# A change to a kernel

A Trainium2 kernel in Tile. Each change is traced through the code before it is run; then its result is given, and at the end why.

## The inputs

From the reference program:

~~~python
D_MODEL = 2048
BATCH = 1
SEQ = 256
DEPTH = 1
HEAD_DIM = 64
A_HEADS = 16
A_KV_HEADS = 2
WINDOW = 128
BLOCK = 128
B_HEADS = 16
KV_RANK = 256
IDX_HEADS = 16
IDX_DIM = 64
TOPK_MAX = 256
NUM_BUCKETS = 32
MAX_DISTANCE = 128
D_FF = 5632
CONV_WIDTH = 3
EPS = 1e-6
NEG_INF = -1e30
IDX_SCALE = IDX_DIM ** -0.5 * IDX_HEADS ** -0.5
MIX_WIDTH = (A_HEADS + B_HEADS) * HEAD_DIM
A_Q = A_HEADS * HEAD_DIM
A_KV = A_KV_HEADS * HEAD_DIM
B_Q = B_HEADS * HEAD_DIM
I_Q = IDX_HEADS * IDX_DIM
IN_WIDTH = A_Q + 2 * A_KV + B_Q + KV_RANK + I_Q + IDX_DIM + IDX_HEADS
SPLIT_POINTS = (
    A_Q,
    A_Q + A_KV,
    A_Q + 2 * A_KV,
    A_Q + 2 * A_KV + B_Q,
    A_Q + 2 * A_KV + B_Q + KV_RANK,
    A_Q + 2 * A_KV + B_Q + KV_RANK + I_Q,
    A_Q + 2 * A_KV + B_Q + KV_RANK + I_Q + IDX_DIM,
)
DEPTH_2 = 2
N_A_LAYERS = DEPTH_2 // 2
N_B_LAYERS = DEPTH_2 - N_A_LAYERS
GM_WIDTH = 2 * D_MODEL
GM_GROUPS = 16
GM_GROUP_DIM = GM_WIDTH // GM_GROUPS
CHUNK = 128
N_HEADS = 16
def setup_inputs(seed=0):
    out = dict(first_inputs(seed))
    for name, value in second_inputs(seed + 1).items():
        if name != "x":
            out[name + "_2"] = value
    return out
def setup_inputs(seed=0):
    import zlib
    import numpy as np
    out = dict(_drawn_inputs(seed))
    spreads = {}
    factors = {'norm_attn': 4.13,
     'attn_sinks': 8.0,
     'kv_norm': 8.0,
     'norm_ffn': 4.026,
     'conv_b': 6.727,
     'norm_final': 2.774,
     'ada_b_2': 3.715,
     'norm_g_2': 8.0,
     'a_ln_g_2': 8.0,
     'a_ln_b_2': 8.0,
     'a_b_s_2': 3.934,
     'kv_ada_b_2': 8.0,
     'kv_norm_g_2': 21.92,
     'kv_g_kva_2': 24.38,
     'kv_g_kn_2': 26.513,
     'kv_g_kr_2': 31.123,
     'b_g_qa_2': 8.0,
     'b_g_qn_2': 26.022,
     'b_g_qr_2': 33.134}
    for name, (base, spread) in spreads.items():
        noise = np.random.default_rng([zlib.crc32(name.encode()), seed]).standard_normal(out[name].shape)
        drawn = base * np.exp(spread * noise) if base else spread * noise
        out[name] = __import__('jax').numpy.asarray(drawn.astype(out[name].dtype))
    for name, factor in factors.items():
        out[name] = (out[name] * factor).astype(out[name].dtype)
    return out
~~~

## The kernel

This version passes the check below. Parts that the changes do not touch are left out, as marked.

~~~python
import math
from contextlib import ExitStack
import numpy as np
import concourse.bacc as bacc
import concourse.bass as bass
import concourse.tile as tile
from concourse import mybir
from concourse.bass_utils import run_bass_kernel_spmd
F32 = mybir.dt.float32
F32R = mybir.dt.float32r
BF16 = mybir.dt.bfloat16
I32 = mybir.dt.int32
AF = mybir.ActivationFunctionType
OP = mybir.AluOpType
AX = mybir.AxisListType
PSUM = bass.MemoryType.PSUM
DRAM = bass.MemoryType.DRAM
P = 128
T = 256
D = 2048
DB = D // P
FF = 5632
GW = 4096
EPS = 1e-6
NEG = -1e30
LOW = -3e38
QF = 11
QG = 8
SLOT = 520
LO = SLOT - T
SLOTS = 36
BUFS = {"t": 9, "pT": 5, "s": 3}
NRAW, NW = 5, 5
WOB = (0, 2)
NPRE, NMID, NF, NG = 3, 2, 6, 5
RP, RWA, RWB, RF, RG, RM = 1.8, 1.25, 1.25, 0.82, 0.5, 0.6
WA = 1024 + 256 + 128 + 128 + 80
LATE = (0, 200, 200)
PAIRS = [(j, 8 + j) for j in range(8)]
COLS = ["sc1", "g1"]
MODS = ["sc1", "sh1", "g1", "sc2", "sh2", "g2", "shA", "scA", "gA", "kvsh", "kvsc", "shB", "scB", "gB"]
def _blocks(w):
    k, n = w.shape
    return w.reshape(k // P, P, n // P, P).transpose(2, 1, 0, 3)
def _cols(v):
    return v.reshape(-1, P).T
def _layout(a):
    c = np.ascontiguousarray
    m = {}
    x = a["x"][0]
# ... lines 51 to 53 left out
    def col(w, j):
        return w[..., j * D:(j + 1) * D]
    def at(m_, a_, k_):
        return {"sh1": col(m_, 0), "sc1": col(m_, 1), "g1": col(m_, 2), "sh2": col(m_, 3),
                "sc2": col(m_, 4), "g2": col(m_, 5), "shA": col(a_[0], 0), "scA": col(a_[0], 1),
                "gA": col(a_[0], 2), "kvsh": col(k_, 0), "kvsc": col(k_, 1), "shB": col(a_[1], 0),
                "scB": col(a_[1], 1), "gB": col(a_[1], 2)}
    ws, bs = at(wm, wa, wk), at(bm, ba, bk)
# ... lines 62 to 66 left out
    def vec(name, v):
        nonlocal at_
        v = _cols(v)
        off[name] = at_
        at_ += v.shape[1]
        parts.append(v)
# ... lines 73 to 131 left out
def _constants():
# ... lines 133 to 158 left out
    k["cosT"] = np.tile(cos.T, (4, 1))
    k["sinT"] = np.tile(sin.T, (4, 1))
    k["cs"] = np.concatenate([cos.reshape(2, P, 32), sin.reshape(2, P, 32)], 2).transpose(1, 0, 2).reshape(P, 128)
    return {n_: np.ascontiguousarray(v) for n_, v in k.items()}
def _turned(ap):
    return _two(ap)[:, :, ::-1]
def _two(ap):
    return ap.rearrange("p (a b) -> p a b", a=2)
class Build:
    def __init__(self, ctx, nc, tc, ap, off, out):
        self.ctx, self.nc, self.tc, self.ap, self.off, self.out = ctx, nc, tc, ap, off, out
        pool = lambda name, **kw: ctx.enter_context(tc.tile_pool(name=name, **kw))
        self.con = pool("con", bufs=1)
        self.wp = pool("wp", bufs=4)
        self.tp = pool("tp", bufs=2)
        self.ab = pool("ab", bufs=SLOTS)
# ... lines 175 to 180 left out
    def bank(self):
        return self.ps.tile([P, 512], F32, name="bank", tag="bank")
    def tmp(self, tag="t", shape=(P, T), dt=F32, bufs=None):
        return self.tp.tile(list(shape), dt, name=tag, tag=tag, bufs=BUFS.get(tag, bufs))
    def act(self):
        return self.ab.tile([P, SLOT], F32R, name="act", tag="ab")
    def pair(self):
        return self.ab.tile([P, 2, T], F32, name="pair", tag="ab")
    def vec(self, name, j=0, n=1):
        o = self.off[name] + j
        return self.vecs[:, o:o + n]
    def load_const(self, name):
        src = self.ap[name]
        t = self.con.tile(list(src.shape), F32, name="k_" + name)
        self.nc.sync.dma_start(t, src)
        return t
    def evac(self, out, in_, scale=1.0, which=None):
        if which is None:
            self.flip ^= 1
            which = self.flip
        if which:
            self.nc.scalar.activation(out, in_, AF.Copy, scale=scale)
        elif scale == 1.0:
            self.nc.vector.tensor_copy(out, in_)
        else:
            self.nc.vector.tensor_scalar(out, in_, scale, None, op0=OP.mult)
    def split(self, src, turned=False):
        ab = self.act()
        hi, lo = ab[:, :T], ab[:, LO:]
        if turned:
            hi, lo, src = _turned(hi), _turned(lo), _two(src)
        self.nc.scalar.activation(hi, src, AF.Copy)
        self.nc.vector.tensor_sub(lo, src, hi.bitcast(F32))
        return ab
    def rsqrt(self, ss, n, scale, more=None):
        nc = self.nc
        x = self.tmp("rs_x", (P, n))
        if more is None:
            nc.vector.tensor_scalar(x, ss, scale, EPS, op0=OP.mult, op1=OP.add)
        else:
            nc.vector.scalar_tensor_tensor(x, ss, scale, more, op0=OP.mult, op1=OP.add)
        h = self.tmp("rs_h", (P, n), I32)
# ... lines 223 to 235 left out
    def diagonal(self, r):
        diag = self.tmp("t", (P, 2, P))
        for tb in range(2):
            self.chain = self.nc.vector.tensor_scalar(diag[:, tb], self.ident, r[:, tb:tb + 1], None, op0=OP.mult).ins
        return diag
    def row(self, diag):
        ps = self.bank()
        self.nc.tensor.matmul(ps[:, :T], self.ones, diag.rearrange("p a b -> p (a b)"), start=True, stop=True)
        out = self.tmp("row", (P, T), bufs=2)
        self.nc.scalar.copy(out, ps[:, :T])
        return out
    def token_sums(self, acc, n=P):
        ps = self.bank()
        for tb in range(2):
            self.nc.tensor.matmul(ps[:, tb:tb + 1], acc[:n, tb * P:(tb + 1) * P], self.ones[:n, :1],
                                  start=True, stop=True)
        return ps[:, :2]
    def add_square(self, acc, src, first, scale=1.0):
        if first:
            self.nc.scalar.activation(acc, src, AF.Square, scale=scale)
        else:
            sq = self.tmp()[:src.shape[0]]
            self.nc.scalar.activation(sq, src, AF.Square, scale=scale)
            self.nc.vector.tensor_add(acc, acc, sq)
    def load(self, src, n=2048):
        raw = self.wp.tile([P, 2048], F32, name="raw", tag="raw", bufs=NRAW)
        self.nc.sync.dma_start(raw[:, :n], src)
        return raw
    def parts(self, raw, lo, hi):
        nc, n = self.nc, hi - lo
        h = self.wp.tile([P, 1024], F32R, name="wh", tag="wh", bufs=NW)
        l = self.wp.tile([P, 1024], F32R, name="wl", tag="wl", bufs=NW)
        nc.scalar.activation(h[:, :n], raw[:, lo:hi], AF.Copy)
        nc.vector.tensor_sub(l[:, :n], raw[:, lo:hi], h[:, :n].bitcast(F32))
        return h, l
    def product(self, ps, hl, xs, first=True, last=True, width=P, ext=0):
        mm = self.nc.tensor.matmul
        h, l = hl
        n = T + ext
        for k, x in enumerate(xs):
            s = slice(k * width, (k + 1) * width)
            mm(ps[:, :n], h[:, s], x[:, :n], start=first and k == 0, stop=False)
            mm(ps[:, :T], h[:, s], x[:, LO:], start=False, stop=False)
            mm(ps[:, :n], l[:, s], x[:, :n], start=False, stop=last and k == len(xs) - 1)
    def weights(self, src, kt, rate):
        raw = self.load(src, kt * P)
        hl = [self.parts(raw, k * P, min(k + 8, kt) * P) for k in range(0, kt, 8)]
        self.step(rate)
        return hl
    def multiplied(self, hl, xs, ext=0):
        ps = self.bank()
        for i, part in enumerate(hl):
            self.product(ps, part, xs[8 * i:8 * i + 8], i == 0, i == len(hl) - 1, ext=ext)
        return ps
    def block(self, src, xs, rate, ext=0):
        return self.multiplied(self.weights(src, len(xs), rate), xs, ext)
    def opening(self, src, n, sums, roots, rest):
        w = [self.weights(src(i), DB, 0) for i in range(NPRE)]
        out = [self.multiplied(w[0], self.xg, 2)]
        diag = self.diagonal(roots(sums()))
        out += [self.multiplied(w[i], self.xg, 2) for i in range(1, NMID)]
        R = self.row(diag)
        out += [self.multiplied(w[i], self.xg, 2) for i in range(NMID, NPRE)]
        with self.tc.issue_after(self.chain):
            rest(0, R)
            for i in range(NPRE, n):
                out.append(self.block(src(i), self.xg, 0, 2))
                rest(i - 2, R)
        return out, R
    def half_blocks(self, src, xs, rate, whole=None, between=None):
        raw = self.load(src)
        out = []
        for e in range(2):
            ps = self.bank()
            if whole is None:
                self.product(ps, self.parts(raw, e * 1024, e * 1024 + 1024), xs)
            else:
                for k, x in enumerate(whole):
                    self.nc.tensor.matmul(ps[:, :T], raw[:, e * 1024 + k * P:e * 1024 + k * P + P], x,
# ... lines 315 to 320 left out
    def token_product(self, banks, hl, xs, width, k0, kt):
        mm = self.nc.tensor.matmul
        h, l = hl
        for kk, x in enumerate(xs):
            s = slice(kk * width, (kk + 1) * width)
            k = k0 + kk
            for tb in range(2):
                xh, xl = x[:, tb * P:(tb + 1) * P], x[:, LO + tb * P:LO + (tb + 1) * P]
                ps = banks[tb][:, :width]
                mm(ps, xh, h[:, s], start=k == 0, stop=False)
                mm(ps, xh, l[:, s], start=False, stop=False)
                mm(ps, xl, h[:, s], start=False, stop=k == kt - 1)
    def token_block(self, srcs, xs, width, rate):
        banks = [self.bank(), self.bank()]
        k = 0
        for src in srcs:
            raw = self.load(src, 4 * width)
            for j in range(2):
                hl = self.parts(raw, j * 2 * width, (j + 1) * 2 * width)
                self.token_product(banks, hl, xs[k:k + 2], width, k, len(xs))
                k += 2
            self.step(rate)
        return banks
    def mod_tile(self, name):
        if name not in self.mod:
            self.mod[name] = [self.con.tile([P, DB], F32, name="m_" + name), 0]
        return self.mod[name][0]
    def condition(self, src):
# ... lines 349 to 351 left out
        self.c_all = self.wp.tile([P, D], F32, name="c_all", tag="c_all", bufs=1)
        if src == "c_row":
            self.nc.sync.dma_start(self.c_all[:1], self.ap[src])
            for q in range(4):
                s = slice(q * 512, q * 512 + 512)
                ps = self.bank()
                self.nc.tensor.matmul(ps, self.ones[:1], self.c_all[:1, s], start=True, stop=True)
                self.nc.scalar.activation(self.c_all[:, s], ps, AF.Silu)
        else:
            self.nc.sync.dma_start(self.c_all, self.ap[src].to_broadcast((P, D)))
            self.nc.scalar.activation(self.c_all, self.c_all, AF.Silu)
    def mod_part(self, name, j):
        i = MODS.index(name)
        self.condition("c_row" if i < 6 else "c2_row")
        raw = self.wp.tile([P, D], F32, name="mraw", tag="raw", bufs=NRAW)
        self.nc.sync.dma_start(raw, self.ap["wmods"][i, j])
        out = self.mod_tile(name)
        with self.tc.high_priority(offset=-self.late):
            self.nc.vector.tensor_tensor_reduce(out=raw, in0=raw, in1=self.c_all, scale=1.0,
                                                scalar=self.vec("b_" + name, j), op0=OP.mult, op1=OP.add,
                                                accum_out=out[:, j:j + 1])
        self.mod[name][1] += 1
    def mod_cols(self, name, q):
        nc = self.nc
        bank = self.bank()
# ... lines 377 to 384 left out
        line = self.tmp()
# ... lines 386 to 407 left out
    def step(self, rate):
        self.credit += rate
        while self.credit >= 1.0:
            self.credit -= 1.0
            next(self.bg, None)
    def need(self, name):
        while name not in self.mod or self.mod[name][1] < DB:
            next(self.bg)
        return self.mod[name][0]
    def gain(self, g, sc, name):
        out = self.con.tile([P, sc.shape[1]], F32, name=name)
        self.nc.vector.scalar_tensor_tensor(out, sc, 1.0, g, op0=OP.add, op1=OP.mult)
        return out
    def modulated(self, R, gain, shift, blocks, whole=None):
        xs = []
        for a in blocks:
            t = self.tmp()
            self.nc.vector.tensor_mul(t, self.X[:, a], R)
            if whole is None:
                f = self.tmp()
            else:
                if a % 2 == 0:
                    two = self.pair()
                f = two[:, a % 2]
                whole.append(f)
            self.nc.scalar.activation(f, t, AF.Identity, bias=shift[:, a:a + 1], scale=gain[:, a:a + 1])
            xs.append(self.split(f))
        return xs
    def scaled(self, b, gain):
        ab = self.act()
        g = gain[:, b:b + 1]
        self.nc.scalar.activation(ab[:, :T], self.X[:, b], AF.Copy, scale=g)
        self.nc.vector.scalar_tensor_tensor(ab[:, LO:], self.X[:, b], g, ab[:, :T].bitcast(F32),
                                            op0=OP.mult, op1=OP.subtract)
        return ab
    def shifts(self, xs, shift):
        nc = self.nc
        hl = self.tmp("shift", (P, DB, 2), F32R, bufs=1)
        nc.scalar.activation(hl[:, :, 0], shift, AF.Copy)
        nc.vector.tensor_sub(hl[:, :, 1], shift, hl[:, :, 0].bitcast(F32))
        for a in range(DB):
            nc.scalar.activation(xs[a][:, T:T + 2], hl[:, a].bitcast(F32), AF.Copy)
    def finish(self, out, ps, R, func):
        nc = self.nc
        b = self.tmp("fin", (P, 1), bufs=4)
        nc.vector.tensor_reduce(b, ps[:, T:T + 2], axis=AX.X, op=OP.add)
        t = self.tmp()
        nc.vector.tensor_mul(t, ps[:, :T], R)
        nc.scalar.activation(out, t, func, bias=b)
    def norm_root(self, blocks, feats):
        acc = self.tmp("nacc", bufs=1)
        for i, b in enumerate(blocks):
            self.add_square(acc[:b.shape[0]], b, i == 0)
        return self.rsqrt(self.token_sums(acc, blocks[0].shape[0]), 2, 1.0 / feats)
    def normed(self, blocks, root, gain):
        R = self.row(self.diagonal(root))
        xs = []
        for i, b in enumerate(blocks):
            f = self.tmp()
            self.nc.vector.scalar_tensor_tensor(f, b, gain[:, i:i + 1], R, op0=OP.mult, op1=OP.mult)
            xs.append(self.split(f))
        return xs
    def residual(self, b, ps, gate):
        self.nc.vector.scalar_tensor_tensor(self.X[:, b], ps[:, :T], gate[:, b:b + 1], self.X[:, b],
                                            op0=OP.mult, op1=OP.add)
# ... lines 473 to 486 left out
    def transposed(self, src, which=1):
        ps = self.bank()
        for i in range(3):
            self.nc.tensor.transpose(ps[:, i * P:(i + 1) * P], src[:, i * P:(i + 1) * P], self.ident)
        out = self.tmp("pT", (P, 384))
        self.evac(out, ps[:, :384], which=which)
        return out
    def values(self, ps, pT, v0, v1):
        mm = self.nc.tensor.matmul
        mm(ps[:, :T], v0, pT[:, :T], start=True, stop=False)
        mm(ps[:, P:T], v1, pT[:, T:3 * P], start=False, stop=True)
    def attend(self, heads, q, kk, vv, h0, step, mask, sinks, whole):
        nc = self.nc
        bias = self.pair()
        src = self.bias[h0:h0 + 1, :]
        nc.sync.dma_start(bias, bass.AP(tensor=src.tensor, offset=src.offset, ap=[[1, P], [step * 384, 2], [1, T]]))
        s = self.tmp("s", (P, 2, 384))
        m = self.tmp("a_m", (P, 2, 2))
        for r, ps in enumerate(self.scores(q, kk, mask)):
            for i, (o, n, b) in enumerate(((0, P, P), (P, T, 0))):
                nc.vector.tensor_tensor_reduce(
                    out=s[:, r, o:o + n], in0=ps[:, o:o + n], in1=bias[:, r, b:b + n], scale=1.0,
                    scalar=LOW if sinks is None else sinks[:, heads[r]:heads[r] + 1],
                    op0=OP.add, op1=OP.max, accum_out=m[:, r, i:i + 1])
        nm = self.tmp("a_nm", (P, 2, 2))
        nc.vector.tensor_scalar(nm, m, -1.0, None, op0=OP.mult)
        sums = self.tmp("a_s", (P, 2, 2))
        for r in range(2):
            for i, (o, n) in enumerate(((0, P), (P, T))):
                nc.scalar.activation(s[:, r, o:o + n], s[:, r, o:o + n], AF.Exp, bias=nm[:, r, i:i + 1],
                                     scale=1.0, accum_out=sums[:, r, i:i + 1])
        if sinks is not None:
            es = self.tmp("a_es", (P, 2, 2))
            for r in range(2):
                nc.scalar.activation(es[:, r], nm[:, r], AF.Exp, bias=sinks[:, heads[r]:heads[r] + 1], scale=1.0)
            t = self.tmp("a_t", (P, 2, 2))
            nc.vector.tensor_add(t, sums, es)
# ... lines 524 to 531 left out
        yield
        ps_o = self.bank()
        mm = nc.tensor.matmul
        for r in range(2):
            mm(ps_o[r * 64:r * 64 + 64, :T], vv(r, 0), pTs[r][:, :T], start=True, stop=False)
        for r in range(2):
            mm(ps_o[r * 64:r * 64 + 64, P:T], vv(r, 1), pTs[r][:, T:3 * P], start=False, stop=True)
        if whole is not None:
            self.nc.scalar.copy(_turned(whole), _two(ps_o[:, :T]))
        yield self.split(ps_o[:, :T], turned=True)
    def setup(self):
        nc = self.nc
        self.vecs = self.load_const("vecs")
        self.ones = self.con.tile([P, P], F32, name="ones")
        nc.vector.memset(self.ones, 1.0)
        self.cact = self.con.tile([P, DB, 32], F32, name="cact")
# ... lines 548 to 550 left out
        self.X = self.con.tile([P, DB, T], F32, name="X")
        self.acc = self.con.tile([P, T], F32, name="ssacc")
# ... lines 553 to 555 left out
        for e in range(2):
            nc.sync.dma_start(self.X[:, 8 * e:8 * e + 8], self.ap["xT"][:, 8 * e:8 * e + 8])
            sq = self.wp.tile([P, 8, T], F32, name="sq8", tag="raw", bufs=NRAW)
            nc.scalar.activation(sq, self.X[:, 8 * e:8 * e + 8], AF.Square)
            acc = self.acc if e == 0 else self.tmp()
            nc.vector.tensor_reduce(acc, sq.rearrange("p a t -> p t a"), axis=AX.X, op=OP.add)
        nc.vector.tensor_add(self.acc, self.acc, acc)
# ... lines 563 to 568 left out
        self.identb = self.con.tile([P, P], BF16, name="identb")
        nc.vector.tensor_copy(self.identb, self.ident)
    def tables(self, pool):
        nc = self.nc
        self.causal = pool.tile([P, 384], F32, name="causal")
        nc.sync.dma_start(self.causal, self.ap["causal"])
        self.sinks = pool.tile([P, 16], F32, name="sinks")
        nc.sync.dma_start(self.sinks, self.ap["sinks"].to_broadcast((P, 16)))
        onehot, bneg, rel = (self.tmp("pT", (32, n)) for n in (384, 384, 32))
        for t, n in ((onehot, "onehot"), (bneg, "bneg"), (rel, "rel_bias")):
            nc.sync.dma_start(t, self.ap[n])
        ps = self.bank()
        nc.tensor.matmul(ps[:32, :384], rel, onehot, start=True, stop=True)
        bt = self.tmp("pT", (32, 384))
        nc.vector.tensor_add(bt, ps[:32, :384], bneg)
        self.bias = self.dr.tile([32, 384], F32, name="bias")
        nc.sync.dma_start(self.bias, bt)
    def first_attention(self):
        nc, ap = self.nc, self.ap
        with self.tc.tile_pool(name="pa", bufs=1, reuse_waits="tile") as pool:
            isc = 64 ** -0.5 * 16 ** -0.5
            rate = RP
            gain = self.con.tile([P, DB], F32, name="gg1")
            xs = []
            def modulated(blocks):
                s = slice(blocks[0], blocks[-1] + 1)
                nc.vector.scalar_tensor_tensor(gain[:, s], self.mod_tile("sc1")[:, s], 1.0,
                                               self.vec("norm_attn", blocks[0], len(blocks)), op0=OP.add, op1=OP.mult)
                xs.extend(self.modulated(self.R, gain, self.mod_tile("sh1"), blocks))
            sums = [self.bank() for _ in range(7)]
            def tile_of(k):
                raw = self.load(ap["w_a"][k], WA)
                x = xs[k]
                hl = [self.parts(raw, 0, 1024), self.parts(raw, 1024, WA)]
                for i in (12, *range(12)):
                    h, l = hl[i // 8]
                    n = 80 if i == 12 else P
                    s = slice(i % 8 * P, i % 8 * P + n)
                    ps = sums[i // 2][:n, i % 2 * T:i % 2 * T + T]
                    mm = nc.tensor.matmul
                    mm(ps, h[:, s], x[:, :T], start=k == 0 and i % 2 == 0, stop=False)
                    mm(ps, h[:, s], x[:, LO:], start=False, stop=False)
                    mm(ps, l[:, s], x[:, :T], start=False, stop=k == DB - 1 and (i % 2 == 1 or i == 12))
            modulated(range(2))
            for q in range(8):
                if q < 7:
                    a = self.mod_cols("sc1", q + 1)
                    next(a)
                    self.mod_part("sh1", 2 * q + 2)
                tile_of(2 * q)
                if q < 7:
                    next(a)
                    next(a, None)
                    self.mod_part("sh1", 2 * q + 3)
                    modulated(range(2 * q + 2, 2 * q + 4))
                tile_of(2 * q + 1)
                if q == 5:
                    self.tables(pool)
            keys = self.pair()
            kiT = keys[:, 0]
            ps = sums[6]
            nc.scalar.copy(kiT[:64], ps[:64, :T])
            nc.scalar.copy(kiT[64:], ps[:64, :T])
            wiT = self.tmp("t", (16, T))
            nc.scalar.activation(_turned(wiT), _two(ps[64:80, :T]), AF.Copy, scale=isc)
            def taken(i, turned):
                out = self.pair()
                o, ps = out.rearrange("p e t -> p (e t)"), sums[i]
                if turned:
                    o, ps = (z.rearrange("p (a b) -> p a b", a=4) for z in (o, ps))
                    o = o[:, :, ::-1]
                nc.scalar.copy(o, ps)
                return out
            qis = [taken(i, True) for i in range(4)]
            kv = taken(5, False)
            ckv = taken(4, False)
            ps = self.bank()
            wi = pool.tile([P, 2, 16], F32, name="wi")
            for tb in range(2):
# ... lines 648 to 650 left out
            def query(n, between=None):
                if n % 2 == 0:
                    q_pairs.append(self.pair())
                ps = self.bank()
                hl = self.weights(ap["w_q"][n], DB, rate)
                self.product(ps, hl[0], xs[:8], True, False)
                if between is not None:
                    between()
                self.product(ps, hl[1], xs[8:], False, True)
                nc.scalar.activation(_turned(q_pairs[n // 2][:, n % 2]), _two(ps[:, :T]), AF.Copy, scale=0.125)
            idx = pool.tile([P, 384], F32, name="idx")
            def index(i, qi):
                for e in range(2):
                    for r, ps in enumerate(self.scores(qi[:, e], kiT)):
                        d = self.tmp("pT", (P, 384))
                        nc.scalar.activation(d, ps[:, :384], AF.Relu)
                        h = 4 * i + 2 * e + r
                        for b, (o, n) in enumerate(((0, P), (P, T))):
                            src = self.causal if h == 0 else idx
                            nc.vector.scalar_tensor_tensor(idx[:, o:o + n], d[:, o:o + n], wi[:, b, h:h + 1],
                                                           src[:, o:o + n], op0=OP.mult, op1=OP.add)
            va = pool.tile([P, 2, P], F32, name="va")
            ps = self.bank()
            for tb in range(2):
                nc.tensor.transpose(ps[:, tb * P:(tb + 1) * P], kv[:, 1, tb * P:(tb + 1) * P], self.ident)
            nc.scalar.copy(va, _two(ps[:, :T]))
            work = [idx, pool.tile([P, 384], F32, name="idx2")]
            def top(rnd):
                a, b = work[rnd % 2], work[1 - rnd % 2]
                for o, n in ((0, P), (P, T)):
                    t = self.tmp("top", (P, 8), bufs=4)
                    nc.vector.max(out=t, in_=a[:, o:o + n])
                    nc.vector.match_replace(out=b[:, o:o + n], in_to_replace=t, in_values=a[:, o:o + n],
                                            imm_value=LOW)
            vh, mix, mix_b, kh = [], [], [], []
            pairs = []
            def whole(j):
                if j % 2 == 0:
                    two = self.pair()
                    pairs.extend((two[:, 0], two[:, 1]))
                return pairs[len(pairs) - 2 + j % 2]
            def first(j):
                g = self.attend(PAIRS[j], q_pairs[j // 2][:, j % 2], kv[:, 0], lambda r, tb: va[:, tb, r * 64:r * 64 + 64],
                                j, 8, None, self.sinks, None)
                next(g)
                return g
            def second(j):
                g = self.attend((2 * j, 2 * j + 1), q_pairs[4 + j // 2][:, j % 2], kh[j // 2][:, j % 2],
                                lambda r, tb: vh[j // 2][:, tb, (j % 2) * P + r * 64:(j % 2) * P + r * 64 + 64],
                                16 + 2 * j, 1, penb, None, whole(j))
                next(g)
                return g
            def values():
                raw = self.load(ap["w_uv"])
                hl = [self.parts(raw, k * 1024, k * 1024 + 1024) for k in range(2)]
                vh.extend(self.pair() for _ in range(4))
                for cb in range(2):
                    s = slice(cb * 512, cb * 512 + 512)
                    banks = [self.bank(), self.bank()]
                    for k in range(2):
                        self.token_product(banks, [x[:, s] for x in hl[k]], cs[k:k + 1], 512, k, 2)
                    for tb in range(2):
                        for e in range(2):
                            self.evac(vh[2 * cb + e][:, tb], banks[tb][:, e * T:e * T + T], which=1)
            def keys_of(half):
                raw = self.load(ap["w_uk"][:, half * 1024:half * 1024 + 1024], 1024)
                hl = self.parts(raw, 0, 1024)
                for i in range(2):
                    kh.append(self.pair())
                    for e in range(2):
                        ps = self.bank()
                        o = (2 * i + e) * T
                        self.product(ps, [x[:, o:o + T] for x in hl], cs)
                        self.evac(kh[-1][:, e], ps[:, :T], which=1)
            gens = []
            for n in range(16):
# ... lines 727 to 739 left out
                if n == 8:
                    pen = work[1]
                    nc.vector.tensor_scalar(pen, idx, LOW / 2, NEG, op0=OP.is_gt, op1=OP.mult)
                    penb = pool.tile([P, 384], BF16, name="penb")
# ... lines 744 to 762 left out
        xg = []
# ... lines 764 to 769 left out
        self.gg, self.xg = gg, xg
    def ffn(self):
# ... lines 772 to 802 left out
        xg = []
        self.acc2 = self.tmp("nacc", bufs=1)
        for q in range(4):
            g2 = self.need("g2")
            if q == 3:
                gA = self.gain(self.vec("nA", 0, DB), self.need("scA"), "ggA0")
                gg = self.con.tile([P, DB], F32, name="ggA")
# ... lines 810 to 818 left out
        self.gg, self.xg = gg, xg
    def gmlp(self):
# ... lines 821 to 823 left out
        with self.tc.tile_pool(name="pg", bufs=1, reuse_waits="tile") as pool:
# ... lines 825 to 827 left out
            def roots(sums):
                s1e = self.tmp("g_s", (P, 2), bufs=1)
                nc.vector.tensor_scalar(s1e, sums[0], EPS / D, EPS * EPS, op0=OP.mult, op1=OP.add)
                return self.rsqrt(sums[1], 2, 1.0 / D, s1e)
            def sums():
                both.extend((self.token_sums(self.acc), self.token_sums(self.acc2)))
                return both
# ... lines 835 to 841 left out
            def gelu_u(q, e, hl=None):
                pu = self.multiplied(hl or self.weights(ap["w_u"][q * QG + e], DB, rate), xs)
                nc.scalar.activation(um[q][e // 2][:, e % 2], pu[:, :T], AF.Gelu_apprx_tanh)
            v = {}
            st = pool.tile([P, 2, 8, 6], F32, name="st")
            for cg in range(8):
                banks = self.token_block([ap["w_v"][cg, kc] for kc in range(4)], xs, 512, rate)
                for tb in range(2):
                    v[tb, cg] = self.ab.tile([P, 512], F32, name="v", tag="ab")
# ... lines 851 to 857 left out
            ag = pool.tile([P, 2, 2], F32, name="ag")
# ... lines 859 to 871 left out
            def gates(q):
                n = QG // 2
                wst = pool.tile([P, n, P], F32, name="wst", tag="wst", bufs=2)
# ... lines 875 to 877 left out
                bs = pool.tile([P, n, P], F32, name="bs", tag="bs")
# ... lines 879 to 882 left out
                for e in range(QG):
# ... lines 884 to 888 left out
                    if e % 2 == 0:
                        pb = self.bank()
                        nc.tensor.matmul(pb[:, :P], self.ones, wst[:, g], start=True, stop=True)
                    pw = self.bank()
                    for n_ in range(2):
                        nc.tensor.matmul(pw[:, n_ * P:n_ * P + P], v[n_, cb // 4][:, cb % 4 * P:cb % 4 * P + P], wst[:, g],
                                         start=True, stop=True)
                    wb = self.tmp("t", (P, P))
                    nc.vector.scalar_tensor_tensor(wb, pb[:, :P], self.vec("lnb", cb), bs[:, g], op0=OP.mult, op1=OP.add)
# ... lines 898 to 902 left out
            mixing = gates(0)
            xg = []
            for q in range(4):
                ys = []
# ... lines 907 to 921 left out
                for b2 in range(8):
                    for e, ps in enumerate(self.half_blocks(ap["w_ao"][q, b2], ys, 0 if q == 3 else rate)):
                        b = 2 * b2 + e
                        self.residual(b, ps, gA)
                        if q == 3:
                            xg.append(self.scaled(b, gg))
                            self.add_square(self.acc, self.X[:, b], b == 0)
            self.xg = xg
    def head_roots(self, src, n, width):
        nc = self.nc
        ss = self.tmp("hn_s", (P, 2, n))
        for tb in range(2):
            sq = self.ab.tile([P, n * width], F32, name="sq", tag="ab")
            nc.scalar.activation(sq, src(tb), AF.Square)
            nc.vector.tensor_reduce(ss[:, tb], sq.rearrange("p (a b) -> p a b", a=n), axis=AX.X, op=OP.add)
        return self.rsqrt(ss.rearrange("p a b -> p (a b)"), 2 * n, 1.0 / width)
    def mla(self):
# ... lines 939 to 941 left out
        with self.tc.tile_pool(name="pm", bufs=1, reuse_waits="tile") as pool:
            kvsh = self.need("kvsh")
            self.shifts(self.xg, kvsh)
            shB = self.need("shB")
            gB = self.gain(self.vec("nB", 0, DB), self.need("scB"), "ggB")
            xs = []
            first, R = self.opening(lambda i: ap["w_dkv"][i], 5, lambda: self.token_sums(self.acc),
                                    lambda ss: self.rsqrt(ss, 2, 1.0 / D),
                                    lambda i, R: xs.extend(self.modulated(R, gB, shB, range(8 * i, min(DB, 8 * i + 8)))))
            two = [self.pair(), self.pair()]
            raw_c = [two[i // 2][:, i % 2] for i in range(4)]
            for i in range(4):
                self.finish(raw_c[i], first[i], R, AF.Identity)
            kr = self.pair()[:, 0]
            self.finish(kr, first[4], R, AF.Identity)
            two = [self.pair(), self.pair()]
            raw_q = [two[i // 2][:, i % 2] for i in range(4)]
            for i in range(4):
                self.evac(raw_q[i], self.block(ap["w_bin"][i], xs, rate)[:, :T])
                if i == 0:
                    root_c = self.norm_root(raw_c, 512)
                if i == 1:
                    ck = self.normed(raw_c, root_c, self.vec("kva", 0, 4))
                if i == 2:
                    root_k = self.norm_root([kr[:64]], 64)
            zs = {}
            def gate(i):
                if i % 2 == 0:
                    zs[i // 2] = self.pair()
                ps = self.block(ap["w_bin"][4 + i], xs, rate)
                nc.scalar.activation(zs[i // 2][:, i % 2], ps[:, :T], AF.Silu)
            def fill(n):
                for _ in range(n):
                    next(more, None)
            def gates():
                for i in range(16):
                    gate(i)
                    yield
            more = gates()
            fill(1)
            root_q = self.norm_root(raw_q, 512)
            Rk = self.row(self.diagonal(root_k))
            fill(1)
            trib = pool.tile([P, P], BF16, name="trib")
            tri = self.tmp("t", (P, P))
            nc.sync.dma_start(tri, ap["tri"])
            nc.vector.tensor_copy(trib, tri)
            kn = self.tmp()
            nc.vector.scalar_tensor_tensor(kn, kr, self.vec("gkr"), Rk, op0=OP.mult, op1=OP.mult)
            rot, cosT, sinT = (self.tmp("t", (P, n)) for n in (P, T, T))
            for t, n in ((rot, "rot"), (cosT, "cosT"), (sinT, "sinT")):
                nc.sync.dma_start(t, ap[n])
            ps = self.bank()
            mm(ps[:, :T], rot, kn, start=True, stop=True)
            t1 = self.tmp()
            nc.vector.tensor_mul(t1, ps[:, :T], sinT)
            nc.vector.tensor_mul(kn, kn, cosT)
            krT = pool.tile([P, T], F32, name="krT")
            nc.vector.tensor_add(krT, t1, kn)
            cq = self.normed(raw_q, root_q, self.vec("gqa", 0, 4))
            cs = self.tmp("t", (P, 2, 64))
            nc.sync.dma_start(cs.rearrange("p a b -> p (a b)"), ap["cs"])
            g = self.tmp("t", (P, 64))
            nc.sync.dma_start(g, ap["g_qr"].to_broadcast((P, 64)))
            rc = pool.tile([P, 2, 64], F32, name="rc")
            rsn = pool.tile([P, 2, 64], F32, name="rsn")
            for tb in range(2):
                for s in range(2):
                    nc.vector.tensor_mul(rc[:, tb, s * 32:s * 32 + 32], cs[:, tb, :32], g[:, s * 32:s * 32 + 32])
                nc.vector.scalar_tensor_tensor(rsn[:, tb, :32], cs[:, tb, 32:], -1.0, g[:, 32:], op0=OP.mult, op1=OP.mult)
                nc.vector.tensor_mul(rsn[:, tb, 32:], cs[:, tb, 32:], g[:, :32])
            def keys(c4):
                banks = self.token_block([ap["w_ukv"][c4]], ck, 512, rate)
                rn = self.head_roots(lambda tb: banks[tb], 4, P)
                kk = self.wp.tile([P, 2, 4, P], F32, name="kk", tag="c_all", bufs=1)
                for tb in range(2):
                    nc.vector.tensor_mul(kk[:, tb], banks[tb].rearrange("p (a b) -> p a b", a=4),
                                         rn[:, tb * 4:tb * 4 + 4].unsqueeze(2).to_broadcast([P, 4, P]))
                yield
                kT = [self.pair(), self.pair()]
                for tb in range(2):
                    ps = self.bank()
                    for h in range(4):
                        nc.tensor.transpose(ps[:, h * P:(h + 1) * P], kk[:, tb, h], self.ident)
                    for half in range(2):
                        nc.scalar.activation(kT[half][:, :, tb * P:(tb + 1) * P], _two(ps[:, half * T:half * T + T]),
                                             AF.Copy, scale=self.vec("gkn"))
                yield kT
            def values(c4):
                banks = self.token_block([ap["w_ukv"][4 + c4]], ck, 512, rate)
                vv = [self.pair(), self.pair()]
                for tb in range(2):
                    for half in range(2):
                        self.evac(vv[half][:, tb], banks[tb][:, half * T:half * T + T])
                return vv
            scale = (128 + 64) ** -0.5
            def queries(g):
                banks = self.token_block([ap["w_uq"][g]], cq, 384, rate)
                rn = self.head_roots(lambda tb: banks[tb][:, :T], 2, P)
                rr = self.head_roots(lambda tb: banks[tb][:, T:384], 2, 64)
                both = []
                for tb in range(2):
                    qn = self.tmp("pT", (P, 384))
                    both.append(qn)
                    nc.vector.tensor_mul(_two(qn[:, :T]), _two(banks[tb][:, :T]),
                                         rn[:, tb * 2:tb * 2 + 2].unsqueeze(2).to_broadcast([P, 2, P]))
                    x = self.tmp("t", (P, 2, 64))
                    nc.vector.tensor_mul(x, _two(banks[tb][:, T:384]),
                                         rr[:, tb * 2:tb * 2 + 2].unsqueeze(2).to_broadcast([P, 2, 64]))
                    ro = _two(qn[:, T:384])
                    nc.vector.tensor_mul(ro, x, rc[:, tb].unsqueeze(1).to_broadcast([P, 2, 64]))
                    y = self.tmp("t", (P, 2, 64))
                    for s in range(2):
                        nc.vector.tensor_mul(y[:, :, s * 32:s * 32 + 32], x[:, :, 32 - s * 32:64 - s * 32],
                                             rsn[:, tb, s * 32:s * 32 + 32].unsqueeze(1).to_broadcast([P, 2, 32]))
                    nc.vector.tensor_add(ro, ro, y)
                yield
                qT = self.pair()
                qr = pool.tile([P, T], F32, name="qr", tag="qr", bufs=2)
                for tb in range(2):
                    ps = self.bank()
                    for i in range(3):
                        nc.tensor.transpose(ps[:, i * P:(i + 1) * P], both[tb][:, i * P:(i + 1) * P], self.ident)
                    nc.scalar.activation(qT[:, :, tb * P:(tb + 1) * P], _two(ps[:, :T]), AF.Copy, scale=self.vec("gqn"))
                    nc.scalar.copy(qr[:, tb * P:(tb + 1) * P], ps[:, T:384])
                yield qT, qr
            def weights(qT, qr, kT):
                s = self.tmp("s", (P, 2, 384))
                m3 = self.tmp("b_m3", (P, 2, 3))
                pss = [self.bank(), self.bank()]
                for r, ps in enumerate(pss):
                    q_, k_ = qT[:, r], kT[:, r]
                    mm(ps[:, :P], q_[:, :P], k_[:, :P], start=True, stop=False)
                    mm(ps[:, P:384], q_[:, P:], k_, start=False, stop=False)
                    mm(ps[:, :P], self.identb, trib, start=False, stop=False)
                    mm(ps[:, T:384], self.identb, trib, start=False, stop=False)
                for part in range(2):
                    for r, ps in enumerate(pss):
                        rows = slice(r * 64, r * 64 + 64)
                        if part == 0:
                            mm(ps[:, :P], qr[rows, :P], krT[rows, :P], start=False, stop=False)
                        else:
                            mm(ps[:, P:384], qr[rows, P:], krT[rows, :], start=False, stop=True)
                for r, ps in enumerate(pss):
                    nc.vector.tensor_reduce(m3[:, r], ps[:, :384].rearrange("p (a b) -> p a b", a=3), axis=AX.X, op=OP.max)
                nm = self.tmp("b_nm", (P, 2, 2))
                nc.vector.tensor_max(m3[:, :, 1:2], m3[:, :, 1:2], m3[:, :, 2:3])
                nc.vector.tensor_scalar(nm, m3[:, :, :2], -scale, None, op0=OP.mult)
                sums = self.tmp("b_s", (P, 2, 2))
                for r in range(2):
                    for i, (o, n) in enumerate(((0, P), (P, T))):
                        nc.scalar.activation(s[:, r, o:o + n], pss[r][:, o:o + n], AF.Exp, bias=nm[:, r, i:i + 1],
                                             scale=scale, accum_out=sums[:, r, i:i + 1])
                rec = self.tmp("b_r", (P, 2, 2))
                nc.vector.reciprocal(rec, sums)
                for r in range(2):
                    for i, (o, n) in enumerate(((0, P), (P, T))):
                        nc.vector.tensor_scalar(s[:, r, o:o + n], s[:, r, o:o + n], rec[:, r, i:i + 1], None, op0=OP.mult)
                return s
            def outputs(g, s, vv):
                pTs = [self.transposed(s[:, r]) for r in range(2)]
                yield
                ys = []
                for r in range(2):
                    ps = self.bank()[:, :T]
                    self.values(ps, pTs[r], vv[:, 0, r * P:(r + 1) * P], vv[:, 1, r * P:(r + 1) * P])
                    y = self.tmp()
                    nc.vector.tensor_mul(y, ps, zs[g][:, r])
                    ys.append(self.split(y))
                yield ys
            def project(half, b2, ys, gB):
                for e, ps in enumerate(self.half_blocks(ap["w_bo"][half, b2], ys, rate)):
                    b = 2 * b2 + e
                    self.residual(b, ps, gB)
                    if half == 1:
                        nc.sync.dma_start(self.out[b], self.X[:, b])
            def projects():
                for b2 in range(8):
                    project(0, b2, ys, gB)
                    yield
            ys, ys2 = [], []
            gB = self.need("gB")
            k1, q1 = keys(0), queries(0)
            next(k1)
            next(q1)
            vv = values(0)
            fill(1)
            kT = next(k1)
            q = next(q1)
            for g in range(8):
                if g == 4:
                    more = projects()
                s = weights(*q, kT[g])
                o = outputs(g, s, vv[g])
                if g < 7:
                    q1 = queries(g + 1)
                    next(q1)
                fill(2 if g < 4 else 1)
                if g % 2 == 1 and g < 7:
                    k1 = keys(g // 2 + 1)
                    next(k1)
                    vv += values(g // 2 + 1)
                else:
                    fill(1)
                next(o)
                if g < 4 or g == 5:
                    fill(1)
                if g < 7:
                    if g % 2 == 1:
                        kT += next(k1)
                    q = next(q1)
                (ys if g < 4 else ys2).extend(next(o))
            for b2 in range(8):
                project(1, b2, ys2, gB)
    def all(self, upto=99):
        self.setup()
        self.first_attention()
        if upto >= 2:
            self.ffn()
        if upto >= 3:
            self.gmlp()
        if upto >= 4:
            self.mla()
        else:
            for b in range(DB):
                self.nc.sync.dma_start(self.out[b], self.X[:, b])
def build(arrays, off, upto=99):
    nc = bacc.Bacc("TRN2", target_bir_lowering=False, num_devices=1, dynamic_dma_scratch_size=1024)
    ap = {n: nc.dram_tensor(f"in_{n}_dram", v.shape, mybir.dt.from_np(v.dtype), kind="ExternalInput").ap()
          for n, v in arrays.items()}
    out = nc.dram_tensor("out_0_dram", (DB, P, T), F32, kind="ExternalOutput").ap()
    with tile.TileContext(nc) as tc, ExitStack() as ctx:
        Build(ctx, nc, tc, ap, off, out).all(upto)
    return nc
def kernel(**inputs):
    arrays, off = _layout({k: np.asarray(v) for k, v in inputs.items()})
    arrays.update(_constants())
    nc = build(arrays, off)
    r = run_bass_kernel_spmd(nc, [{f"in_{n}_dram": v for n, v in arrays.items()}], core_ids=[0])
    out = np.asarray(r.results[0]["out_0_dram"])
    return np.ascontiguousarray(out.transpose(2, 0, 1).reshape(1, T, D))
~~~

## The check

Each version is built for the chip and then run in the instruction-level simulator with its race detector on. The run must end, and the outputs must be finite and agree with the reference within bounds. A version can fail by a data race, a semaphore race, a deadlock, NaN or inf, wrong values, a read of memory that it has not written, or a refusal by the build. The simulator fills memory that was never written with NaN and refuses most reads of bytes that still belong to an earlier tile. Tile gives a tile its slot at its first write; tiles of one tag take their slots in the order in which the code first writes them, while other ready work may be reordered; a deadlock over slots is found when the kernel is built.

## Change 1, to the kernel above

~~~diff
--- before.py
+++ after.py
@@ -28,11 +28,11 @@
 QG = 8
 SLOT = 520
 LO = SLOT - T
-SLOTS = 36
+SLOTS = 32
 BUFS = {"t": 9, "pT": 5, "s": 3}
-NRAW, NW = 5, 5
+NRAW, NW = 6, 5
 WOB = (0, 2)
-NPRE, NMID, NF, NG = 3, 2, 6, 5
+NPRE, NF, NG = 3, 6, 5
 RP, RWA, RWB, RF, RG, RM = 1.8, 1.25, 1.25, 0.82, 0.5, 0.6
 WA = 1024 + 256 + 128 + 128 + 80
 LATE = (0, 200, 200)
@@ -291,11 +291,14 @@
         return self.multiplied(self.weights(src, len(xs), rate), xs, ext)
     def opening(self, src, n, sums, roots, rest):
         w = [self.weights(src(i), DB, 0) for i in range(NPRE)]
-        out = [self.multiplied(w[0], self.xg, 2)]
+        out = [self.bank() for _ in range(2)]
+        self.product(out[0], w[0][0], self.xg[:8], True, False, ext=2)
         diag = self.diagonal(roots(sums()))
-        out += [self.multiplied(w[i], self.xg, 2) for i in range(1, NMID)]
+        self.product(out[0], w[0][1], self.xg[8:], False, True, ext=2)
+        self.product(out[1], w[1][0], self.xg[:8], True, False, ext=2)
         R = self.row(diag)
-        out += [self.multiplied(w[i], self.xg, 2) for i in range(NMID, NPRE)]
+        self.product(out[1], w[1][1], self.xg[8:], False, True, ext=2)
+        out += [self.multiplied(w[i], self.xg, 2) for i in range(2, NPRE)]
         with self.tc.issue_after(self.chain):
             rest(0, R)
             for i in range(NPRE, n):
@@ -581,8 +584,10 @@
         nc.tensor.matmul(ps[:32, :384], rel, onehot, start=True, stop=True)
         bt = self.tmp("pT", (32, 384))
         nc.vector.tensor_add(bt, ps[:32, :384], bneg)
+        return bt
+    def table_out(self, bt):
         self.bias = self.dr.tile([32, 384], F32, name="bias")
-        nc.sync.dma_start(self.bias, bt)
+        self.nc.sync.dma_start(self.bias, bt)
     def first_attention(self):
         nc, ap = self.nc, self.ap
         with self.tc.tile_pool(name="pa", bufs=1, reuse_waits="tile") as pool:
@@ -622,8 +627,10 @@
                     self.mod_part("sh1", 2 * q + 3)
                     modulated(range(2 * q + 2, 2 * q + 4))
                 tile_of(2 * q + 1)
-                if q == 5:
-                    self.tables(pool)
+                if q == 4:
+                    bt = self.tables(pool)
+                if q == 6:
+                    self.table_out(bt)
             keys = self.pair()
             kiT = keys[:, 0]
             ps = sums[6]
@@ -958,11 +965,11 @@
             raw_q = [two[i // 2][:, i % 2] for i in range(4)]
             for i in range(4):
                 self.evac(raw_q[i], self.block(ap["w_bin"][i], xs, rate)[:, :T])
-                if i == 0:
+                if i == 1:
                     root_c = self.norm_root(raw_c, 512)
-                if i == 1:
+                if i == 2:
                     ck = self.normed(raw_c, root_c, self.vec("kva", 0, 4))
-                if i == 2:
+                if i == 3:
                     root_k = self.norm_root([kr[:64]], 64)
             zs = {}
             def gate(i):
@@ -998,6 +1005,7 @@
             nc.vector.tensor_mul(kn, kn, cosT)
             krT = pool.tile([P, T], F32, name="krT")
             nc.vector.tensor_add(krT, t1, kn)
+            fill(1)
             cq = self.normed(raw_q, root_q, self.vec("gqa", 0, 4))
             cs = self.tmp("t", (P, 2, 64))
             nc.sync.dma_start(cs.rearrange("p a b -> p (a b)"), ap["cs"])
@@ -1127,6 +1135,7 @@
             vv = values(0)
             fill(1)
             kT = next(k1)
+            fill(1)
             q = next(q1)
             for g in range(8):
                 if g == 4:
@@ -1136,7 +1145,7 @@
                 if g < 7:
                     q1 = queries(g + 1)
                     next(q1)
-                fill(2 if g < 4 else 1)
+                fill(2 if g == 3 else 1)
                 if g % 2 == 1 and g < 7:
                     k1 = keys(g // 2 + 1)
                     next(k1)
~~~

### Trace

1. The diff, hunk by hunk.
- Constants: tag "ab" falls from 36 to 32 slots, tag "raw" rises from 5 to 6, and `NMID` goes.
- `opening`: `out[0]` and `out[1]` are two "bank" tiles. Their products are cut in halves around `diagonal` and `row`.
- `tables` returns `bt` (tag "pT"). `table_out` writes DRAM `self.bias`.
- First attention: `tables` runs at q == 4, `table_out` at q == 6.
- `mla`: `root_c`, `ck` and `root_k` each move one block later.
- `mla`: one `fill(1)` after `krT`, and one after `kT = next(k1)`.
- Loop over g: `fill(2 if g < 4 else 1)` becomes `fill(2 if g == 3 else 1)`.

2. Space. An "ab" slot is 520 * 4 = 2080 bytes, so four fewer save 8320. A "raw" slot is 2048 * 4 = 8192. The net is 128 bytes less, so space is no problem.

3. Opening. `weights` gives two parts per block, `w[0][0]` for k 0..7 and `w[0][1]` for k 8..15. The first call has first=True, last=False, the second False, True. Only k == 0 of the first half starts the group, and only the last l-product stops it. Do the sums or the row land in an open group's bank? `token_sums` and `row` take their own `self.bank()`, and live tiles have separate banks. `ext=2` is passed by keyword and n = 258 matches `finish`. With NPRE = 3, `out` has entries 0, 1, 2 before the loop adds the others. `NMID` has no other printed use. Six "wh" parts over five slots need `w[0][0]` released, and its product waits on no later part. This closes.

4. Table. `bt` is written by `tensor_add` at q == 4 and read by the DMA at q == 6. `self.bias` is read only in `attend`, reached through `first` and `second` after the q loop. At most four "pT" tiles (`onehot`, `bneg`, `rel`, `bt`) come from here, against five slots. `nc` stays local in `tables`, and `table_out` uses `self.nc`. This closes on the printed lines.

5. Moved norms. `root_c` is made at i == 1 and read at i == 2. `root_k` is made at i == 3 and read by `Rk` afterwards. `ck` is first read in `keys(0)`. Every name exists before its read.

6. Are all 16 gates run before `more = projects()`? Before the loop: 1, 1, 1 (after `krT`), 1 (after `values(0)`), 1 (after `kT`) = 5. g = 0: 1 + 1 + 1 = 3. g = 1: 1 + 1 = 2. g = 2: 3. g = 3: 2 + 1 = 3. The total is 16, so gates 0..15 all run and `zs[7]` exists. Projects get 2 calls in each of g = 4..7, 8 in all. Values close.

7. Do 32 "ab" slots suffice in `opening`? `self.xg` holds 16, read until the last block of the loop. `rest(0)` and `rest(1)` write 16 `xs` before that block. This makes 32 exactly, and it fits. `raw_c` comes after the last read of `xg`.

8. Slots before the g loop. `xs` 16, `ck` 4, `cq` 4 (each `normed` splits four blocks). `raw_c`, `kr` and `raw_q` are read for the last time before `cq` ends. Gates 0..4 create `zs[0..2]`, 3. `vv` 2, `kT` 2, `qT` 1. The sum is 16+4+4+3+2+2+1 = 32, just enough.

9. g = 0. `weights` is the last reader of `kT[0]` and `qT`, so 30 remain. A `sq` tile makes 31 and is released. Gates 5, 6, 7 create `zs[3]`, 31. The next `qT` gives 32. `outputs(0)` then writes two `ys` splits. Does the first block? The r = 1 matmuls and `tensor_mul` need only banks and a "t" tile, so they can go ahead and release `zs[0]` and `vv[0]`. After both splits: `xs` 16, `ck` 4, `cq` 4, `zs[1..3]` 3, `vv[1]` 1, `kT[1]` 1, `qT` 1, `ys` 2 = 32. No cycle here.

10. g = 1. `weights` releases `kT[1]` and `qT`, 30. `fill(1)` is gate 8 and creates `zs[4]`, 31. `keys(1)` uses a passing `sq`. `values(1)` writes two new `vv` pairs, then `next(k1)` writes `kT[2]` and `kT[3]`, then `next(q1)` writes `qT`, in that tag order.

11. Can early releases cover this? The most favourable case lets `outputs(1)` run its products early, freeing `zs[1]` and `vv[1]`. At the first write of `kT[3]` the holders are: `xs` 16, `ck` 4, `cq` 4, `zs[2..4]` 3, `ys` 2, `vv[2..3]` 2, `kT[2..3]` 2. That is 33 against 32.

12. Can any of those be freed by other ready work?
- `xs` is read by gates up to 15. Gates 10 to 15 come after `weights(2)` in code, whose banks are first written by matmuls that read the new `qT` and `kT[2]`. Banks are first written in code order, so those gates cannot pass.
- `ck` is read by `token_block` in keys and values 2 and 3, and `cq` by `queries(3)` onward; both need later banks too.
- `zs[2]` needs `outputs(2)`, hence `weights(2)`. `zs[3]` and `zs[4]` come later still.
- `ys` is read by `projects`, from g = 4. `vv[2]` is read in `outputs(2)`, and `kT[2]` in `weights(2)`.
`kT[3]` waits for a release, and every release waits on work behind `kT[3]` or `qT`. That is a cycle.

13. Is this count compatible with the earlier constant? With 36 slots, the same point including `qT`, and with `zs[1]` and `vv[1]` still held, is 16+4+4+4+3+2+2+1 = 36, which fits. The count agrees with the old value, and the slower gates do not lower it at g = 1, since `zs[4]` is still created before `values(1)`.

14. Hidden slot use in the first attention, ffn and gmlp cannot be counted and is not needed. No race, unwritten read or wrong value was found. The shortage in `mla` holds under every allowed reordering and is met while slots are allocated, at the build. The forecast is a deadlock over the "ab" slots.

Verdict before the run: it deadlocks (chance of passing: 4 in 100).

### Result

The version deadlocked.

~~~text
DeadlockException: Deadlock detected!
Tile bs_16536 (needed by I-16537, InstDMACopy from kernel.py::886) is waiting for a slot of tag 'bs' (without tag= or offset=, a tile's tag is its name) of pool 'pg' (bufs=1); all of that tag's slots are held by bs_15919.
Tile wst_18155 (needed by I-18156, InstDMACopy from kernel.py::882) is waiting for a slot of tag 'wst' (without tag= or offset=, a tile's tag is its name) of pool 'pg' (bufs=2); all of that tag's slots are held by wst_15916, wst_16533.
Tile v_15527 (needed by I-15528, InstActivation from kernel.py::858) is waiting for a slot of tag 'ab' of pool 'ab' (bufs=32); all of that tag's slots are held by act_14180, act_14187, act_14194, act_14201, act_14208, act_14215, act_14222, act_14229, act_14295, act_14302, act_14309, act_14316, act_14323, act_14330, act_14337, act_14344, pair_14430, pair_14431, pair_14432, v_14605, v_14608, v_14764, v_14767, v_14916, v_14919, v_15068, v_15071, v_15220, v_15223, v_15372, v_15375, v_15524.
Tile raw_16158 (needed by I-16159, InstDMACopy from kernel.py::262) is waiting for a slot of tag 'raw' (without tag= or offset=, a tile's tag is its name) of pool 'wp' (bufs=6); all of that tag's slots are held by mraw_15855, raw_15781, raw_15845, raw_15931, raw_16005, raw_16084.
Tile wh_15937 (needed by I-15939, InstActivation from kernel.py::268) is waiting for a slot of tag 'wh' (without tag= or offset=, a tile's tag is its name) of pool 'wp' (bufs=5); all of that tag's slots are held by wh_15783, wh_15787, wh_15847, wh_15851, wh_15933.
If the tiles on a line above must be live at the same time, raise bufs= for their tag or give some of them another tag.
  line 1188, in kernel: nc = build(arrays, off)
  line 1182, in build: with tile.TileContext(nc) as tc, ExitStack() as ctx:
~~~

## Trying a fix

The deadlock is met in `gmlp`, before the `mla` shortage of step 11. The "ab" line lists 16 `act` tiles, 3 `pair` tiles and 13 `v` tiles: all 32 slots. `v_15527`, the fourteenth, waits. The loop over `cg` and `tb` makes 16 `v` tiles, while its later `token_block` calls still read all 16 `xs`; the pairs are likely the gelu results in `um`. That needs 35, and 36 with the fourth pair that `QG` = 8 implies. The "bs", "wst", "raw" and "wh" lines are likely work behind it. `SLOTS = 32` set this off. A repair must supply 36 slots, which also covers step 11's 33. `NRAW` = 6 spent 8192 of the 8320 bytes saved, so that buffer goes back too; the other hunks stay.

~~~diff
--- before.py
+++ after.py
@@ -29,7 +29,7 @@
 SLOT = 520
 LO = SLOT - T
-SLOTS = 32
+SLOTS = 36
 BUFS = {"t": 9, "pT": 5, "s": 3}
-NRAW, NW = 6, 5
+NRAW, NW = 5, 5
 WOB = (0, 2)
 NPRE, NF, NG = 3, 6, 5
~~~

With 36 slots the `v` loop fits, and space returns to that of the passing kernel. The risk is `mla` at g = 3: gate 14 creates `zs[7]`, which makes 36, before `keys(2)` asks for a `sq`. Only gate 15 can then release `xs`. It writes into `zs[7]`, so it needs no new "ab" slot and can run ahead on free banks. This reordering, and the left-out lines, keep some doubt. Chance of passing: 77 in 100.

The patched version passed the check.

The run confirms that the "ab" shortage is gone under the check; the patched version was not run on a chip. The patch cures it by taking back the slot cut, and with it the sixth raw buffer. Whether 36 slots with `NRAW` = 6 would fit was not run, and no other hunk was tested alone. The cause's "its later `token_block` calls still read all 16 `xs`" is false: by the numbers of the held "raw" and "wh" tiles, the cg = 7 products were already placed, and `gelu_u` reads `xs` afterwards. The calls of `gelu_u` are in left-out lines, so that they follow the loop is inferred from the same numbers. "A repair must supply 36 slots" is too strict: 36 were enough, but neither 35 slots nor another order of the writes was run.

## Why change 1 failed

The rule comes from the code and the message: tiles that must be live together cannot exceed the slots of their tag. In `gmlp` the inputs stay live through the whole `v` loop, because `gelu_u` multiplies them after it, and `gates` reads the `v` tiles only later. Before the change the tag had enough slots for inputs, results and pairs together.

On a chip. The build stops while the instructions are being ordered, so no program exists and nothing reaches a chip.

The trace in hindsight. Right constant, wrong place: steps 8 to 12 follow the "ab" shortage into `mla`, while the build stopped earlier, in `gmlp`. The `mla` sums recount correctly, but that second shortage was not run. The patched version keeps the same `fill` calls and has 36 slots, and it builds.

Step 14 is false in saying that slot use in gmlp "cannot be counted and is not needed". The printed loop and the reads of `xs` in `gelu_u` already point to 32 slots before any `um` pair. Step 14's "met while slots are allocated, at the build" is borne out, but in `gmlp`. The edits of steps 3 to 6 passed together in the patched version, in the simulator.

To carry over. When a change cuts the slots of a shared tag, count its live tiles in every phase that uses the tag, in program order. Start with loops such as the `v` loop, which pile up results while all their inputs stay live.
